# A change to a kernel

A Trainium2 kernel in raw Bass. Each change is traced through the code before it is run; then its result is given, and at the end why.

## The inputs

From the reference program:

~~~python
D_MODEL = 1024
BATCH = 1
SEQ = 512
DEPTH = 1
GRID_W = 64
N_HEADS = 16
HEAD_DIM = D_MODEL // N_HEADS
ATTN_WIDTH = N_HEADS * HEAD_DIM
WIN_ROWS = 8
WIN_COLS = 16
Q_COLS = 16
K_COLS = 32
N_CBLK = GRID_W // Q_COLS
LRU_WIDTH = D_MODEL
LRU_BLOCKS = 16
LRU_BLOCK = LRU_WIDTH // LRU_BLOCKS
LRU_C = 8.0
CONV_W = 4
CONV_LEFT = 2
D_FF = 2816
FFN_RES = 0.5
EPS = 1e-6
IN_WIDTH = 2 * LRU_WIDTH + 3 * ATTN_WIDTH + 2 * D_MODEL
DEPTH_2 = 2
HEAD_DIM_2 = 64
SC_WIDTH = 512
SC_TAPS = 3
DA_HEADS = 8
DA_WIDTH = DA_HEADS * HEAD_DIM_2
DA_PAIRS = ((128, 1), (512, 4), (2048, 16))
CC_WIDTH = 512
CC_TAPS = 31
SB_HEADS = 8
SB_WIDTH = SB_HEADS * HEAD_DIM_2
BLOCK_Q = 128
FFN_TAPS = 3
REL_BUCKETS = 32
REL_MAX_DIST = 2048
N_EVEN = (DEPTH_2 + 1) // 2
N_ODD = DEPTH_2 // 2
EVEN_IN = 3 * SC_WIDTH + 3 * DA_WIDTH
EVEN_MIX = SC_WIDTH + DA_WIDTH
ODD_IN = 2 * CC_WIDTH + 3 * SB_WIDTH
ODD_MIX = CC_WIDTH + SB_WIDTH
_drawn_inputs = setup_inputs
def setup_inputs(seed=0):
    out = dict(first_inputs(seed))
    for name, value in second_inputs(seed + 1).items():
        if name != "x":
            out[name + "_2"] = value
    return out
def setup_inputs(seed=0):
    import zlib
    import numpy as np
    out = dict(_drawn_inputs(seed))
    spreads = {}
    factors = {'norm_ffn1': 3.245,
     'norm_mix': 3.57,
     'q_norm': 8.0,
     'k_norm': 8.0,
     'rel_pos_bias': 14.614,
     'norm_ffn2': 13.157,
     'b_cc_2': 133.9,
     'ln_cc_b_2': 200.0,
     'b_ffn_conv_2': 123.933,
     'conv_b': 2.892,
     'norm_g_2': 18.804,
     'rel_bias_2': 63.088,
     'ln_cc_g_2': 64.0}
    for name, (base, spread) in spreads.items():
        noise = np.random.default_rng([zlib.crc32(name.encode()), seed]).standard_normal(out[name].shape)
        drawn = base * np.exp(spread * noise) if base else spread * noise
        out[name] = __import__('jax').numpy.asarray(drawn.astype(out[name].dtype))
    for name, factor in factors.items():
        out[name] = (out[name] * factor).astype(out[name].dtype)
    return out
~~~

## The kernel

This version passes the check below. Parts that the changes do not touch are left out, as marked.

~~~python
from collections import namedtuple
from contextlib import ExitStack
import numpy as np
import concourse.bass as bass
from concourse import mybir
P = 128
SEQ = 512
D = 1024
DT = D // P
FF = 2816
FT = FF // P
EPS = 1e-6
# ... lines 13 to 21 left out
TILES = 30
# ... lines 23 to 39 left out
def Names(**things):
    return namedtuple("Names", list(things))(**things)
def wait(eng, sem, value):
    if not (isinstance(value, int) and value <= 0):
        eng.wait_ge(sem, value)
# ... lines 45 to 50 left out
    def __init__(self, dram, bodies, per, K, early=False, extra=None, split=None, first=None, banks=None):
# ... lines 52 to 56 left out
        self.bank = {4: (0, 1, 2, 3), 5: (0, 1, 2, 3, 0), 6: (0, 1, 2, 3, 0, 1), 7: (0, 1, 2, 3, 0, 1, 2)}[per] if banks is None else banks
        self.n0 = Stream.units_before
        self.last, Stream.newest = Stream.newest, self
        self.early = 4 if early else 2
# ... lines 61 to 90 left out
def gated_recurrence_mixer(k, st, t, site):
    bank, S, free, scratch = k.bank, k.S, k.free, k.scratch
    N = st.bodies
    FIRST_BANK = (5, 6, 7, 0, 1, 2, 3)
# ... lines 95 to 123 left out
    M = k.sems("m1_", "evac gab_free zeroed sqk g2 g2p gth gelu qk_stat qk_rs qk_rr qkn conv gates gate_act t2_sqrt lru ix "
                      "v_tr v_ev scores biased negmax exps rden scaled p_tr p_ev pv bias_ready run_loaded gw_loaded "
                      "mask_loaded y1 gab yatt_used y_f y_hi y_ready hsum scaled0")
# ... lines 127 to 158 left out
    def evac(act, u, j):
# ... lines 160 to 167 left out
        if j == 0:
            wait(act, M.conv, 4 * u)
            act.activation(xr[:, 2:2 + SEQ], src, ACT.Copy).then_inc(M.evac, 1)
        elif j in (1, 2):
            wait(act, M.qkn, 2 * u)
            act.activation(qk[:, j - 1], src, ACT.Copy).then_inc(M.evac, 1)
        elif j == 3:
            wait(act, M.v_tr, 2 * u)
            act.activation(perm(vT[:]), rows_of(src), ACT.Copy).then_inc(M.evac, 1)
        elif j == 4:
            wait(act, M.gelu, 2 * u)
            act.activation(gr[:], src, ACT.Copy).then_inc(M.evac, 1)
# ... lines 180 to 188 left out
    def act_probT(act, p, s):
        act.wait_ge(M.p_tr, 4 * p + (s + 1))
        wait(act, M.pv, 4 * p + (s - 1))
        act.activation(probT[:, s % 2], bank[6][:], ACT.Copy).then_inc(M.p_ev, 1)
    def act_gates(act, p, d):
        wait(act, M.lru, 6 * p + (3 * d - 3))
        for g, dst in ((0, t2), (1, ti)):
# ... lines 196 to 206 left out
    def act(act, after):
        def body(p, units, tail):
# ... lines 209 to 220 left out
            for n in range(2):
                wait(act, M.hsum, p)
                act.wait_ge(M.evac, PER * p + (2 + n))
                act.activation(sqk[:, n], qk[:, n], ACT.Square).then_inc(M.sqk, 1)
# ... lines 225 to 231 left out
            if tail:
                act.wait_ge(M.y_f, p)
                act.activation(k.tile_of(k.H, site.y + p - 1), y[:], ACT.Copy).then_inc(M.y_hi, 1)
# ... lines 235 to 238 left out
            act.activation(g2[:], gr[:], ACT.Square).then_inc(M.g2, 1)
# ... lines 240 to 255 left out
            act.activation(v_tok[:, 0:4], bank[6][:].rearrange("p (a n) -> p a n", a=4), ACT.Copy).then_inc(M.v_ev, 1)
# ... lines 257 to 284 left out
        act.activation(k.tile_of(k.H, site.y + N - 1), y[:], ACT.Copy).then_inc(M.y_hi, 1)
    def dve_scores(dve, p, s):
# ... lines 287 to 290 left out
        hh, pr = s % 2, s // 2
# ... lines 292 to 306 left out
        both = prob[:, s % 2].rearrange("p (b n) -> p b n", b=2)
# ... lines 308 to 320 left out
    def dve_tail(dve, q):
        dve.wait_ge(M.pv, 4 * q + 4)
        dve.wait_ge(M.gab, 2 * q + 2)
        wait(dve, M.y_hi, q)
        wait(dve, M.y_ready, q)
# ... lines 326 to 329 left out
    def dve_low(dve, q):
        dve.wait_ge(M.y_hi, q + 1)
        dve.tensor_tensor(k.tile_of(k.L, site.y + q), y[:], k.tile_of(k.H, site.y + q).bitcast(F32), ALU.subtract)\
           .then_inc(M.y_ready, 1)
    def dve_scaled(dve, j):
# ... lines 335 to 340 left out
        dst = (xr[:, 2:2 + SEQ], qk[:, 0], qk[:, 1], None, gr[:], tha[:], thb[:])[j]
        dve.tensor_tensor(dst, src, by, ALU.mult).then_inc(M.evac if j < 5 else M.scaled0, 1)
# ... lines 343 to 417 left out
    def y_ready(pe):
        return lambda f: pe.wait_ge(M.y_ready, f + 1)
    early = (0, 1, 2, 3, 4, 5, 6)
# ... lines 421 to 443 left out
    def pe_pv_pair(pe, p, pr):
# ... lines 445 to 456 left out
        for l in last:
            l.then_inc(M.pv, 1)
# ... lines 459 to 533 left out
    def pool(pool):
# ... lines 535 to 570 left out
            pool.wait_ge(M.gab, 2 * p + 2)
            pool.tensor_tensor(y1[:], y1[:], gate_a[:], ALU.mult).then_inc(M.y1, 1)
        pool.wait_ge(M.mask_loaded, 16)
# ... lines 574 to 585 stand in the diff
    bank, S, scratch = k.bank, k.S, k.scratch
    N, PER = st.bodies, st.per
    FIRST_BANK = (5, 6, 7, 0, 1, 2)
# ... lines 589 to 608 left out
    M = k.sems("m2_", "evac cu cc yc yc_hi yc_low v_tr v_ev scores biased negmax exps rden scaled p_tr p_ev pv "
                      "bias_loaded tab_in tab_mm tab_sum tab_out y_f y_hi y_low")
    def load_params(act, u):
        wait(act, M.biased, 8 * u)
        for hh in range(2):
            src = bass.AP(tensor=t["dist_table"].tensor, offset=DIST * 2 * u + (DIST * hh + 1), ap=[[1, P], [1, SEQ]])
            act.dma_start(bias[:, hh], src).then_inc(M.bias_loaded, 16)
# ... lines 616 to 626 left out
    def evac(act, u, j):
# ... lines 628 to 633 left out
        if j in (0, 1):
            wait(act, M.scores, 8 * u)
            act.activation(qk[:, j], src, ACT.Copy, scale=0.125 if j == 0 else 1.0).then_inc(M.evac, 1)
        elif j == 2:
            wait(act, M.v_tr, u)
            act.activation(vT[:], src, ACT.Copy).then_inc(M.evac, 1)
        elif j == 3:
            wait(act, M.yc, u)
            act.activation(gb[:], src, ACT.Copy).then_inc(M.evac, 1)
        else:
            wait(act, M.cu, u)
            act.activation((gc, xa)[j - 4][:], src, ACT.Copy).then_inc(M.evac, 1)
# ... lines 646 to 650 left out
    def act_probT(act, p, s):
        w = score_tile(s // 2)
        act.wait_ge(M.p_tr, 8 * p + (s + 1))
        wait(act, M.pv, 8 * p + (s - 1))
        act.activation(probT[:, s % 2, 0:w], bank[T_BANK[s % 2]][:, 0:w], ACT.Copy).then_inc(M.p_ev, 1)
# ... lines 656 to 666 left out
    def act(act, after):
        def body(p, units, prev, tail):
# ... lines 669 to 691 left out
            if tail:
                act.wait_ge(M.y_f, p)
                act.activation(k.tile_of(k.H, site.y + p + 3), y[:], ACT.Copy).then_inc(M.y_hi, 1)
# ... lines 695 to 699 left out
            act.activation(v_tok[:], bank[6][:].rearrange("p (a n) -> p a n", a=4), ACT.Copy).then_inc(M.v_ev, 1)
# ... lines 701 to 713 left out
            act.activation(k.tile_of(k.H, site.y + p), yc[:], ACT.Copy).then_inc(M.yc_hi, 1)
# ... lines 715 to 727 left out
    def dve_scores(dve, p, s):
        hh, i = s % 2, s // 2
# ... lines 730 to 747 left out
    def dve_scaled(dve, j):
        dve.wait_ge(S.mm_done, st.done(0, j))
        dve.wait_ge(S.rstd_done, site.norm + 1)
        dst, src, by = (qk[:, 0], qk[:, 1], vT[:], gb[:], gc[:], xa[:])[j], bank[FIRST_BANK[j]][:], k.rstd_mix[:]
        if j == 0:
            dve.scalar_tensor_tensor(dst, src, 0.125, by, ALU.mult, ALU.mult).then_inc(M.evac, 1)
        else:
            dve.tensor_tensor(dst, src, by, ALU.mult).then_inc(M.evac, 1)
# ... lines 756 to 771 left out
    def dve(dve, after):
        def body(p, units, prev, tail):
# ... lines 774 to 787 left out
            if tail:
                dve.wait_ge(M.pv, 8 * p)
# ... lines 790 to 833 left out
    def y_ready(pe):
        return lambda f: pe.wait_ge(M.yc_low, f + 1) if f < 4 else pe.wait_ge(M.y_low, f - 3)
    early = (0, 1, 2, 4, 5, 6)
    def pe_score_pair(pe, p, i):
# ... lines 838 to 840 left out
        for hh in range(2):
            pe.matmul(bank[4 + hh][:, 0:score_tile(i)], qk[64 * hh:64 * hh + 64, 0, P * i:P * i + P],
                      qk[64 * hh:64 * hh + 64, 1, 0:score_tile(i)], start=True, stop=True).then_inc(M.scores, 1)
# ... lines 844 to 859 left out
    def pe_pv_pair(pe, p, i):
# ... lines 861 to 866 left out
        for l in last:
            l.then_inc(M.pv, 1)
    def v_ready(pe):
        return lambda f: pe.wait_ge(S.v_ready, site.v0 + f + 1)
    def pe(pe, c, after):
# ... lines 872 to 936 left out
            body(p, True, True, True)
        body(N - 1, False, True, True)
# ... lines 939 to 950 stand in the diff
    gp = scratch("m3", "gp", [2, PAD + SEQ])
    gpH = scratch("m3", "gpH", [2, PAD + SEQ], F32R)
    gpL = scratch("m3", "gpL", [2, PAD + SEQ], F32R)
    acc = scratch("m3", "acc", [2, SEQ])
    cv = scratch("m3", "cv", [4, SEQ])
    qk = scratch("m3", "qk", [2, SEQ])
    vT = scratch("m3", "vT", [SEQ])
    rest = scratch("m3", "rest", [2, SEQ])
    beta = scratch("m3", "beta", [4, SEQ])
    later = scratch("m3", "later", [2, SEQ + 2])
    awT = scratch("m3", "awT", [2, SEQ])
    v_tok = scratch("m3", "v_tok", [4, P])
    zeros = scratch("m3", "zeros", [SEQ])
    before = scratch("m3", "before", [P])
    beforeR = scratch("m3", "beforeR", [P], F32R)
    identR = scratch("m3", "identR", [P], F32R)
    ln_sq = scratch("m3", "ln_sq", [2, SEQ])
# ... lines 968 to 971 left out
    M = k.sems("m3_", "zeroed mask_loaded rounded ev_g ev_a ev_q ev_k ev_v ev_c sg gp gp_hi gp_lo cv r_tr r_ev v_tr v_ev "
                      "scores sig scan aw a_tr a_ev pv y_hi y_low ln_add ln_mean ln_c ln_sq ln_var ln_rs ln_g silu yc_hi "
# ... lines 974 to 979 stand in the diff
    def out_of(role, p):
        return unit_bank(at_unit[role, p])[:]
# ... lines 982 to 989 left out
    def act(act, after):
        def hi(n):
            if n < len(STICK_UNITS):
                k.split_hi(act, st, n // 4, n % 4)
            else:
                k.split_hi(act, after, 0, n - len(STICK_UNITS))
        def gate(p):
            act.wait_ge(M.ev_g, p + 1)
            act.activation(gs[:, p % 2], gs[:, p % 2], ACT.Sigmoid).then_inc(M.sg, 1)
        def gp_high(p):
# ... lines 1000 to 1005 left out
            act.activation(gpH[:, p % 2], gp[:, p % 2], ACT.Copy).then_inc(M.gp_hi, 1)
        def take_q(p):
            act.wait_ge(S.mm_done, unit_done("q", p))
            wait(act, M.scores, 8 * p)
            act.activation(qk[:, 0], out_of("q", p), ACT.Copy).then_inc(M.ev_q, 1)
        def take_v(p):
            act.wait_ge(S.mm_done, unit_done("v", p))
            wait(act, M.v_tr, p)
            act.activation(vT[:], out_of("v", p), ACT.Copy).then_inc(M.ev_v, 1)
        def tokens_v(p):
            act.wait_ge(M.v_tr, p + 1)
            wait(act, M.pv, 8 * p)
            for n in range(4):
                act.activation(v_tok[:, n], bank[3][:, P * n:P * n + P], ACT.Copy, scale=r_v[:, n:n + 1])\
                   .then_inc(M.v_ev, 1)
        def sig(p, i):
            w = score_tile(i)
            for hh in range(2):
                s = 2 * i + hh
                act.wait_ge(M.scores, 8 * p + s + 1)
                wait(act, M.scan, 8 * p + s - 1)
                act.activation(rest[:, hh, 0:w], bank[4 + hh][:, 0:w], ACT.Sigmoid, scale=r_neg[:, i:i + 1])\
                   .then_inc(M.sig, 1)
                wait(act, M.a_tr, 4 * p + i - 1)
                act.activation(beta[:, s % 4, 0:w], bank[4 + hh][:, 0:w], ACT.Sigmoid, scale=r_pos[:, i:i + 1])\
                   .then_inc(M.sig, 1)
        def take_awT(p, i):
            w = score_tile(i)
            act.wait_ge(M.a_tr, 4 * p + i + 1)
            wait(act, M.pv, 8 * p + 2 * i)
            if i < 2:
# ... lines 1037 to 1044 stand in the diff
        act.wait_ge(M.mask_loaded, 16)
        act.activation(beforeR[:], before[:], ACT.Copy).then_inc(M.rounded, 1)
        act.activation(identR[:], k.ident[:], ACT.Copy).then_inc(M.rounded, 1)
# ... lines 1048 to 1055 left out
        act.activation(r_v[:], strided, ACT.Copy).then_inc(M.r_ev, 1)
        act.activation(r_pos[:], strided, ACT.Copy, scale=0.125).then_inc(M.r_ev, 1)
        act.activation(r_neg[:], strided, ACT.Copy, scale=-0.125).then_inc(M.r_ev, 1)
# ... lines 1059 to 1109 left out
        take_awT(2, 1)
# ... lines 1111 to 1113 left out
        take_awT(2, 2)
# ... lines 1115 to 1117 left out
        take_awT(2, 3)
        hi(25)
        y_high(2)
        tokens_v(3)
        sig(3, 1)
        take_awT(3, 0)
        hi(26)
        hi(27)
        sig(3, 2)
        take_awT(3, 1)
# ... lines 1128 to 1139 stand in the diff
        act.activation(ln_sum[:], ln_sum[:], ACT.Exp, scale=-0.5).then_inc(M.ln_rs, 1)
        def silu(n):
            act.wait_ge(M.ln_g, n + 1)
            act.activation(cv[:, n], cv[:, n], ACT.Silu, bias=col("ln_cc_b_2", n)).then_inc(M.silu, 1)
        def yc_high(n):
# ... lines 1145 to 1157 stand in the diff
                k.split_lo(dve, st, n // 4, n % 4)
            else:
                k.split_lo(dve, after, 0, n - len(STICK_UNITS))
        def scaled(role, p, dst, done):
            dve.wait_ge(S.mm_done, unit_done(role, p))
            dve.wait_ge(S.rstd_done, site.norm + 1)
            dve.tensor_tensor(dst, out_of(role, p), k.rstd_mix[:], ALU.mult).then_inc(done, 1)
        def gate_and_a(p):
            wait(dve, M.gp, p - 1)
            scaled("g", p, gs[:, p % 2], M.ev_g)
            scaled("a", p, ar[:, p % 2], M.ev_a)
        def take_k(p):
            wait(dve, M.scores, 8 * p)
            scaled("k", p, qk[:, 1], M.ev_k)
        def gated(p):
# ... lines 1173 to 1179 stand in the diff
            dve.wait_ge(M.gp_hi, p + 1)
            if p >= 2:
                dve.wait_ge(S.mm_done, unit_done("c", p - 2))
            dve.tensor_tensor(gpL[:, p % 2], gp[:, p % 2], gpH[:, p % 2].bitcast(F32), ALU.subtract).then_inc(M.gp_lo, 1)
        def taps(p, first, last):
            for n in range(first, last):
# ... lines 1186 to 1203 stand in the diff
            w = score_tile(s // 2)
            dve.wait_ge(M.sig, 16 * p + 2 * s + 1)
            wait(dve, M.aw, 8 * p + s - 1)
            out = later[:, s % 2, SEQ - w:SEQ]
            dve.tensor_tensor_scan(out=out[:, ::-1], data0=rest[:, s % 2, 0:w][:, ::-1], data1=zeros[:, 0:w], initial=1.0,
                                   op0=ALU.mult, op1=ALU.add).then_inc(M.scan, 1)
        def aw(p, s):
            w = score_tile(s // 2)
            dve.wait_ge(M.sig, 16 * p + 2 * s + 2)
            dve.wait_ge(M.scan, 8 * p + s + 1)
            dve.tensor_tensor(beta[:, s % 4, 0:w], beta[:, s % 4, 0:w], later[:, s % 2, SEQ - w + 1:SEQ + 1], ALU.mult)\
               .then_inc(M.aw, 1)
        def weights(p, i):
            scan(p, 2 * i)
            scan(p, 2 * i + 1)
            aw(p, 2 * i)
            aw(p, 2 * i + 1)
        def y_lower(p):
            dve.wait_ge(M.y_hi, p + 1)
            dve.tensor_tensor(k.L[:, site.y + 4 + p], bank[7][:], k.H[:, site.y + 4 + p].bitcast(F32), ALU.subtract)\
               .then_inc(M.y_low, 1)
        def ln_adds(n):
            dve.wait_ge(M.ev_c, n + 1)
            wait(dve, M.ln_add, n - 1)
            dve.tensor_tensor(ln_sum[:], cv[:, 0] if n == 1 else ln_sum[:], cv[:, n], ALU.add).then_inc(M.ln_add, 1)
        gate_and_a(0)
        gate_and_a(1)
        dve.memset(gp[:, :, 0:PAD], 0.0).then_inc(M.zeroed, 1)
# ... lines 1232 to 1235 left out
        taps(0, 0, 3)
        lo(6)
        gp_low(0)
        taps(0, 3, 8)
        lo(7)
        take_k(0)
        taps(0, 8, 13)
        lo(8)
        taps(0, 13, 15)
        weights(0, 0)
        taps(0, 15, 18)
        lo(9)
# ... lines 1248 to 1254 stand in the diff
        weights(0, 2)
        taps(1, 0, 3)
        lo(11)
        gp_low(1)
        weights(0, 3)
        taps(1, 3, 6)
        lo(12)
        take_k(1)
        taps(1, 6, 13)
        lo(13)
        y_lower(0)
        weights(1, 0)
        taps(1, 13, 18)
# ... lines 1268 to 1274 stand in the diff
        weights(1, 2)
        taps(2, 0, 4)
        lo(16)
        gate_and_a(3)
        gp_low(2)
        weights(1, 3)
        taps(2, 4, 5)
        lo(17)
        taps(2, 5, 12)
        lo(18)
        take_k(2)
        y_lower(1)
# ... lines 1287 to 1293 stand in the diff
        with_pe_taps(1)
        weights(2, 1)
        gp_low(3)
        taps(3, 0, 2)
        lo(21)
        weights(2, 2)
        taps(3, 2, 6)
        lo(22)
        take_k(3)
        weights(2, 3)
        taps(3, 6, 9)
        lo(23)
        weights(3, 0)
        taps(3, 9, 15)
        lo(24)
        y_lower(2)
        lo(25)
        weights(3, 1)
        with_pe_taps(2)
        ln_adds(1)
        lo(26)
# ... lines 1315 to 1330 stand in the diff
               .then_inc(M.ln_g, 1)
        for n in range(4):
# ... lines 1333 to 1338 stand in the diff
    def pe(pe, c, after):
        taken = {"g": M.ev_g, "a": M.ev_a, "q": M.ev_q, "k": M.ev_k, "v": M.ev_v, "c": M.ev_c}
        def unit(n):
# ... lines 1342 to 1350 left out
            if role != "c":
                k.unit_product(pe, st, n // 4, n % 4, out, k.HL, site.u, True, True)
                return
# ... lines 1354 to 1364 stand in the diff
            if i == 0:
                pe.wait_ge(M.ev_q, p + 1)
                pe.wait_ge(M.ev_k, p + 1)
# ... lines 1368 to 1370 left out
            for hh in range(2):
                pe.matmul(bank[4 + hh][:, 0:w], qk[64 * hh:64 * hh + 64, 0, P * i:P * i + P],
                          qk[64 * hh:64 * hh + 64, 1, 0:w], start=True, stop=False)
            for hh in range(2):
                pe.matmul(bank[4 + hh][:, w - P:w], identR[:], beforeR[:], start=False, stop=True).then_inc(M.scores, 1)
        def v_tokens(p):
            pe.wait_ge(M.ev_v, p + 1)
            pe.wait_ge(M.r_ev, 3)
            wait(pe, M.a_ev, 8 * p)
# ... lines 1380 to 1382 left out
        def turned(p, i):
            w = score_tile(i)
            pe.wait_ge(M.aw, 8 * p + 2 * i + 2)
            wait(pe, M.a_ev, 8 * p + 2 * i)
            if i == 0:
                pe.wait_ge(M.ev_a, 2)
# ... lines 1389 to 1395 stand in the diff
        def pv(p, i):
            pe.wait_ge(M.a_ev, 8 * p + 2 * i + 2)
            if i == 0:
                pe.wait_ge(M.v_ev, 4 * p + 4)
                pe.wait_ge(M.ev_g, 2)
                wait(pe, M.y_low, p)
            for n in range(i + 1):
                last = [pe.matmul(bank[7][64 * hh:64 * hh + 64, P * i:P * i + P], v_tok[:, n, 64 * hh:64 * hh + 64],
# ... lines 1404 to 1413 stand in the diff
        for n in range(4):
            last = pe.transpose(bank[3][:, P * n:P * n + P], k.rstd_mix[:, P * n:P * n + P], k.ident[:])
# ... lines 1416 to 1422 left out
        turned(0, 0)
        unit(8)
        pv(0, 0)
        score(0, 2)
        turned(0, 1)
        unit(9)
        pv(0, 1)
        score(0, 3)
        turned(0, 2)
# ... lines 1432 to 1467 left out
        turned(2, 2)
        unit(21)
        pv(2, 2)
        turned(2, 3)
        score(3, 0)
        unit(22)
        pv(2, 3)
        v_tokens(3)
        score(3, 1)
        turned(3, 0)
        unit(23)
        pv(3, 0)
        score(3, 2)
        turned(3, 1)
        pe.wait_ge(M.ev_v, 4)
        fill(2)
        pv(3, 1)
        score(3, 3)
# ... lines 1486 to 1506 stand in the diff
    Stream.loads_before = [0] * 5
    GU1 = Stream(t["w_ffn1_gu"], FT // 2, 4, 8)
    DN1 = Stream(t["w_ffn1_down"], 4, 4, 11)
    IN1 = Stream(t["w_in"], 8, 7, 8)
    OUT1 = Stream(t["w_out"], 2, 4, 8, early=True)
# ... lines 1512 to 1514 left out
    OUT2 = Stream(t["w_out_even_2"], 2, 4, 8, early=True, split=(2, 3, 0, 1))
# ... lines 1516 to 1518 left out
    OUT3 = Stream(t["w_out_odd_2"], 2, 4, 8, early=True, split=(2, 3, 0, 1))
    GU4 = Stream(t["w_up_2b"], FT // 2, 4, 8, extra=18, first=(2, 3, None, None))
    DN4 = Stream(t["w_down_2b"], 4, 4, 11, split=(0, 1, 2, 1))
    with ExitStack() as ctx:
# ... lines 1523 to 1532 left out
        H = at("H", [TILES, SEQ], H0, F32R)
        L = at("L", [TILES, SEQ], L0, F32R)
# ... lines 1535 to 1544 left out
        ones_half = at("ones_half", [P], o + 384)
# ... lines 1546 to 1579 left out
        bank = [ctx.enter_context(nc.psum_tensor(f"bank{b}", [P, 512], F32)) for b in range(8)]
        def sems(prefix, names):
            return Names(**{n: ctx.enter_context(nc.semaphore(prefix + n)) for n in names.split()})
        S = sems("", "consts gains hi_done lo_done mm_done sq_done ssq_done sq2_done ssq2_done stat_done rs_done rstd_done"
                     " uh_done u_ready vf_done vh_done v_ready gate_ev silu_done conv_done prod_done ah_done"
                     " a_ready proj_ev x_upd post_t down_t small out_done acc_done lam_exp held_dve held_pool"
                     " part_done part_ev part_sq part_sum part_stat part_rs part_rstd part_g part_t part_x")
# ... lines 1587 to 1599 left out
        def site(st, u, norm, u0, by, lead, stat_bank, stat_after, rstd, post=None, mix=None, v=None, v0=None, y=None,
                 scratch=None):
# ... lines 1602 to 1625 left out
        def split_hi(act, st, i, j):
            wait(act, S.mm_done, st.before("split", i, j))
            act.wait_ge(raw_loaded[st.raw[j]], st.loaded(i, j))
            act.activation(split_at(st, i, j)[0], raw_at(st, j), ACT.Copy).then_inc(S.hi_done, 1)
        def split_lo(dve, st, i, j):
            dve.wait_ge(S.hi_done, st.done(i, j))
            w_h, w_l = split_at(st, i, j)
            dve.tensor_tensor(w_l, raw_at(st, j), w_h.bitcast(F32), ALU.subtract).then_inc(S.lo_done, 1)
        def products(pe, st, i, j, out, rhs, k0, ks, start, stop):
            xh, xl = rhs
            for k in ks:
                w_h, w_l = (w[:, k * P:(k + 1) * P] for w in split_at(st, i, j))
                pe.matmul(out, w_h, xh[:, k0 + k], start=start and k == ks[0], stop=False)
                pe.matmul(out, w_h, xl[:, k0 + k], start=False, stop=False)
                last = pe.matmul(out, w_l, xh[:, k0 + k], start=False, stop=stop and k == ks[-1])
            return last
        def unit_product(pe, st, i, j, out, rhs, k0, start, stop, ready=None):
            pe.wait_ge(S.lo_done, st.done(i, j))
            if ready is None:
                products(pe, st, i, j, out, rhs, k0, range(st.K), start, stop).then_inc(S.mm_done, 1)
# ... lines 1646 to 1678 left out
        def square_tile(act, q, m, src, odd):
            wait(act, S.ssq_done, 8 * q + m - 1)
            act.activation(square[:, odd], src, ACT.Square).then_inc(S.sq_done, 1)
# ... lines 1682 to 1688 left out
        def root(act, c, on, dst):
# ... lines 1690 to 1692 left out
            act.activation(dst[:], rs[:], ACT.Exp, scale=-0.5).then_inc(S.rstd_done, 1)
            c.norms += 1
        def scaled_hi(act, site, n):
            act.activation(tile_of(H, site.u + n), tile_of(xT, n), ACT.Copy, scale=site.gain(n)).then_inc(S.uh_done, 1)
        def scaled_lo(dve, site, n):
            dve.wait_ge(S.uh_done, site.u0 + 1 + n)
            dve.scalar_tensor_tensor(tile_of(L, site.u + n), tile_of(xT, n), site.gain(n),
                                     tile_of(H, site.u + n).bitcast(F32), ALU.mult, ALU.subtract).then_inc(S.u_ready, 1)
        def enter_act(act, c, site):
# ... lines 1702 to 1708 left out
            for n in range(DT):
# ... lines 1710 to 1712 left out
                act.activation(square[:, n % 2], xT[:, n], ACT.Square).then_inc(S.sq2_done, 1)
# ... lines 1714 to 1745 left out
        def normal_act(act, site, lo, hi):
            for n in range(lo, hi):
                act.wait_ge(S.vf_done, site.v0 + n + 1)
                act.activation(H[:, site.v + n], hf[:, n % 2], ACT.Copy).then_inc(S.vh_done, 1)
# ... lines 1750 to 1780 left out
        def ffn_act(act, c, site, ab, conv, after):
# ... lines 1782 to 1795 left out
            def up(i, b):
                act.wait_ge(S.prod_done, f0 + 2 * i + b + 1)
                act.activation(tile_of(H, ab + 2 * i + b), prod[:, b], ACT.Copy).then_inc(S.ah_done, 1)
# ... lines 1799 to 1826 left out
        def ffn_dve(dve, c, site, ab, conv, after):
# ... lines 1828 to 1838 left out
            def taps(i, b):
                if conv is None:
                    return
                w, _ = conv
                acc0 = v0 + b + 1
                dve.wait_ge(S.acc_done, acc0 + 2 * i)
                for n, shift in enumerate((1, 2)):
                    if n:
                        dve.wait_ge(S.conv_done, 2 * (acc0 - 1) + 1 + 4 * i)
                    dve.scalar_tensor_tensor(silu_g[:, b, shift:], gate_s[:, b, 0:SEQ - shift],
                                             colr(w, (2 - shift) * FT + 2 * i + b), silu_g[:, b, shift:], ALU.mult,
                                             ALU.add).then_inc(S.conv_done, 1)
# ... lines 1851 to 1876 left out
            if site.lead == 4:
# ... lines 1878 to 1880 left out
                taps(0, 1)
# ... lines 1882 to 1885 left out
                taps(1, 0)
# ... lines 1887 to 1892 left out
            split_lo(dve, after, 0, 0)
            gate(i, 1)
            low(i, 0)
            taps(i, 1)
            split_lo(dve, after, 0, 1)
            product(i, 1)
# ... lines 1899 to 1908 stand in the diff
                for j in range(4):
                    m, part = j // upm, j % upm
                    per = 4 // upm
# ... lines 1912 to 1918 stand in the diff
                        last.then_inc(S.mm_done, 1)
                    else:
                        unit_product(pe, st, i, j, bank[m][:], (H, L), ab + part * st.K, part == 0, part == upm - 1,
                                     (lambda k: ready(part * st.K + k)) if first and m == 0 else None)
            if late is None:
                pe.wait_ge(S.prod_done, FT * c.ffns - 1)
            body(0, True)
            with pe.Fori(1, st.bodies - (1 if nxt.st is None else 0)) as i:
                body(i, False)
            if nxt.st is None:
                parts_pe(pe, c, st, ab)
            elif nxt.post is not None:
                column_sum(pe, c, 4, False)
                keep_busy(pe, 18, 7)
            c.projs += 1
        HALVES = (slice(0, HALF_T), slice(HALF_T, SEQ))
        def last_split(st, i, j):
            return (lastH[:], lastL[:]) if j == 3 else split_at(st, i, j)
        def parts_pe(pe, c, st, ab):
# ... lines 1938 to 1942 left out
            for h, cols_h in enumerate(HALVES):
                for m in range(2):
# ... lines 1945 to 1947 left out
                    for j in (2 * m, 2 * m + 1):
                        if h == 0:
                            pe.wait_ge(S.lo_done, st.done(i, j))
                        w_h, w_l = last_split(st, i, j)
# ... lines 1952 to 1961 left out
        def parts_act(act, c, st, nxt):
# ... lines 1963 to 1967 left out
            for j in range(4):
                if j == 3:
                    act.wait_ge(S.mm_done, st.n0)
                    act.wait_ge(raw_loaded[st.raw[j]], st.loaded(i, j))
                    act.activation(lastH[:], raw_at(st, j), ACT.Copy).then_inc(S.hi_done, 1)
# ... lines 1973 to 1993 left out
        def parts_dve(dve, c, st, nxt):
            i, q = st.bodies - 1, c.projs + 1
            for j in range(4):
# ... lines 1997 to 2001 left out
                if j == 1:
                    dve.wait_ge(S.mm_done, st.done(i - 1, 3))
                    dve.tensor_tensor(mixT[:, nxt.mix + DT - 3], bank[1][:], rstd[:], ALU.mult).then_inc(S.proj_ev, 1)
# ... lines 2005 to 2027 left out
        def proj_act(act, c, st, nxt, meanwhile):
# ... lines 2029 to 2032 left out
            def squares(i, j):
                if j % upm == upm - 1:
# ... lines 2035 to 2037 left out
                    if nxt.post is None:
                        wait(act, S.ssq_done, 8 * q + n - 1)
                        scaled_hi(act, nxt, n)
                        act.activation(square[:, m % 2], tile_of(xT, n), ACT.Square).then_inc(S.sq_done, 1)
# ... lines 2042 to 2070 left out
        def proj_dve(dve, c, st, scale, nxt, meanwhile):
# ... lines 2072 to 2075 left out
            def take(i, j):
# ... lines 2077 to 2082 left out
                if nxt.post is not None and ffn_rstd:
                    dve.tensor_tensor(tile_of(mixT, nxt.mix + n), src, rstd[:], ALU.mult).then_inc(S.proj_ev, 1)
                elif nxt.post is not None:
                    dve.tensor_copy(tile_of(mixT, nxt.mix + n), src).then_inc(S.proj_ev, 1)
# ... lines 2087 to 2122 left out
            elif ffn_rstd:
                add_square(dve, q, DT - 2, 0)
                dve.wait_ge(S.mm_done, st.done(st.bodies - 1, 3))
                dve.tensor_tensor(mixT[:, nxt.mix + DT - 1], bank[per - 1][:], rstd[:], ALU.mult).then_inc(S.proj_ev, 1)
                add_square(dve, q, DT - 1, 1)
            else:
                add_square(dve, q, DT - 2, 0)
                add_square(dve, q, DT - 1, 1)
                dve.tensor_copy(mixT[:, nxt.mix + DT - 1], bank[per - 1][:]).then_inc(S.proj_ev, 1)
            c.downs += ffn_rstd and nxt.post is None
            c.projs += 1
        k = Names(bank=bank, S=S, free=free, scratch=scratch, sems=sems, load_unit=load_unit, split_hi=split_hi,
# ... lines 2135 to 2206 left out
        def _(dve):
# ... lines 2208 to 2250 left out
            for n, (kind, *rest) in enumerate(phases):
                if kind == "ffn":
                    ffn_dve(dve, c, rest[0], rest[1], conv_cols(rest[2]), phases[n + 1][1])
                elif kind == "proj":
                    proj_dve(dve, c, rest[0], rest[2], rest[3], small_constants if n == 1 else None)
                    if rest[3].st is not None:
                        enter_dve(dve, c, rest[3])
                else:
                    mixers[rest[1]].dve(dve, rest[2])
        @block.tensor
        def _(pe):
# ... lines 2262 to 2264 left out
            for kind, *rest in phases:
                if kind == "ffn":
                    ffn_pe(pe, c, rest[0])
# ... lines 2268 to 2277 stand in the diff
        def _(pool):
            c = Tally()
            for kind, *rest in phases:
                if kind == "mix":
                    mixers[rest[1]].pool(pool)
# ... lines 2283 to 2285 left out
def shape_constants():
    heads1 = np.zeros((P, P), np.float32)
    heads1[:64, :64] = heads1[64:, 64:] = 1.0 / 64
    win = np.full((P, 3, 256), NEG, np.float32)
# ... lines 2290 to 2307 left out
    before = np.where(np.arange(P)[None, :] < np.arange(P)[:, None], 0.0, NEG).astype(np.float32)
# ... lines 2309 to 2312 left out
def laid_out(x):
# ... lines 2314 to 2331 left out
    out["cols"] = np.ascontiguousarray(np.concatenate(pieces, 1))
    out["xT"] = np.ascontiguousarray(x["x"][0].T.reshape(DT, P, SEQ).swapaxes(0, 1))
    gates = np.zeros((8, P, 4, P), np.float32)
# ... lines 2335 to 2338 left out
    rpb = np.zeros((16, RPB_DR, RPB_W), np.float32)
    rpb[:, :, 16:16 + RPB_DC] = x["rel_pos_bias"][0]
    out["rpb"] = np.ascontiguousarray(rpb.reshape(16, -1)[:, ::-1])
# ... lines 2342 to 2344 left out
    out["w_in"] = np.ascontiguousarray(interleaved(x["w_in"][0][:, MIX1_ORDER], 7))
    out["w_out"] = units(x["w_out"][0], 8)
    out["w_ffn2_gu"] = interleaved(x["w_ffn2_gu"][0], 2)
    out["w_ffn2_down"] = units(x["w_ffn2_down"][0], 11)
    out["w_in_even_2"] = interleaved(x["w_in_even_2"][0][:, MIX2_ORDER], 6)
# ... lines 2350 to 2358 stand in the diff
    out["w_out_odd_2"] = units(x["w_out_odd_2"][0], 8)
    for layer, name in enumerate("ab"):
        out[f"w_up_2{name}"] = interleaved(x["w_up_2"][layer], 2)
        out[f"w_down_2{name}"] = units(x["w_down_2"][layer], 11)
    return out
def kernel(**inputs):
    import concourse.bacc as bacc
    from concourse.bass_utils import run_bass_kernel_spmd
    arrays = laid_out({name: np.asarray(a) for name, a in inputs.items()})
# ... lines 2368 to 2374 left out
    return np.ascontiguousarray(y.transpose(2, 1, 0).reshape(1, SEQ, D))
~~~

## The check

Each version is built for the chip and then run in the instruction-level simulator with its race detector on. The run must end, and the outputs must be finite and agree with the reference within bounds. A version can fail by a data race, a semaphore race, a deadlock, NaN or inf, wrong values, a read of memory that it has not written, or a refusal by the build. The simulator fills memory that was never written with NaN and refuses most reads of bytes that still belong to an earlier tile. The race detector takes semaphore waits and drains, with what follows from them, as order. Queue order serves between TensorE's matmuls and transposes, except in the row-tile case below; on another engine it does not order a compute instruction's write after an earlier compute instruction's read, whatever the distance. It also counts as data races, when nothing orders them, two engines on one PSUM bank and 32-partition quadrant, reads included; two matmuls from different row tiles of one tiling mode into one bank and quadrant; and two Pool instructions in which different Q7 cores both read or both write the same 16 partitions, the cores being counted from each operand's start partition. A wait on an engine's compute instruction covers its earlier compute instructions. Most reads of SBUF or PSUM bytes last written under another tensor's name are refused, padding included.

## Change 1, to the kernel above

~~~diff
--- before.py
+++ after.py
@@ -574,12 +574,13 @@
         body(0)
         with pool.Fori(1, N) as p:
             body(p)
-    return Names(sp=sp, act=act, dve=dve, pe=pe, pool=pool, y_ready=y_ready, late=(7,))
+    return Names(sp=sp, act=act, dve=dve, pe=pe, pool=pool, y_ready=y_ready, late=(7,), outer=0)
 STICK_UNITS = (("a", 0), ("g", 0), ("a", 1), ("g", 1), ("q", 0), ("k", 0), ("v", 0), ("a", 2), ("g", 2), ("q", 1), ("k", 1),
                ("v", 1), ("c", 0), ("a", 3), ("g", 3), ("q", 2), ("k", 2), ("v", 2), ("c", 1), ("q", 3), ("k", 3), ("v", 3),
                ("c", 2), ("c", 3))
 CC_TAPS = 31
-VE_TAPS = CC_TAPS - 8
+PE_TAPS = (6, 6, 6, 8)
+VE_TAPS = tuple(CC_TAPS - n for n in PE_TAPS)
 def score_tile(i):
     return P * (i + 1)
 def conv_attention_mixer(k, st, t, site):
@@ -939,12 +940,13 @@
         body(N, False, False, True)
     def pool(pool):
         pass
-    return Names(sp=sp, act=act, dve=dve, pe=pe, pool=pool, y_ready=y_ready, late=(3, 7))
+    return Names(sp=sp, act=act, dve=dve, pe=pe, pool=pool, y_ready=y_ready, late=(3, 7), outer=0)
 def stick_mixer(k, st, t, site):
     bank, S, scratch, col = k.bank, k.S, k.scratch, k.col
     at_unit = {unit: n for n, unit in enumerate(STICK_UNITS)}
     FIRST_BANK = (4, 5, 6, 7)
-    PAD, SUMS = CC_TAPS - 1, VE_TAPS + 1
+    PAD = CC_TAPS - 1
+    SUMS = tuple(sum(n + 1 for n in VE_TAPS[:p]) for p in range(5))
     k.free("m3", site.scratch)
     gs = scratch("m3", "gs", [2, SEQ])
     ar = scratch("m3", "ar", [2, SEQ])
@@ -974,6 +976,10 @@
                       "yc_low")
     def unit_bank(n):
         return bank[FIRST_BANK[n] if n < 4 else (1, 0, 2)[(n - 4) % 3]]
+    def turned_bank(p, i, hh):
+        return bank[6 if hh == 0 else 4 if (p, i) == (3, 3) else 3]
+    def squared(n):
+        return (ln_sq, gs)[n // 2][:, n % 2]
     def unit_done(role, p):
         n = at_unit[role, p]
         return st.done(n // 4, n % 4)
@@ -1037,8 +1043,8 @@
                 act.activation(awT[:, :, 0:w], bank[6][:, 0:2 * w].rearrange("p (h n) -> p h n", h=2), ACT.Copy)\
                    .then_inc(M.a_ev, 2)
             else:
-                for hh, b in enumerate((6, 3)):
-                    act.activation(awT[:, hh, 0:w], bank[b][:, 0:w], ACT.Copy).then_inc(M.a_ev, 1)
+                for hh in range(2):
+                    act.activation(awT[:, hh, 0:w], turned_bank(p, i, hh)[:, 0:w], ACT.Copy).then_inc(M.a_ev, 1)
         def y_high(p):
             act.wait_ge(M.pv, 8 * p + 8)
             act.activation(k.H[:, site.y + 4 + p], bank[7][:], ACT.Copy).then_inc(M.y_hi, 1)
@@ -1128,12 +1134,9 @@
         sig(3, 3)
         act.preload_act_table_set(NORM_TABLES)
         take_awT(3, 2)
-        take_awT(3, 3)
         for n in range(4):
             act.wait_ge(M.ln_c, n + 1)
-            wait(act, M.ln_var, n - 1)
-            act.activation(ln_sq[:, n % 2], cv[:, n], ACT.Square).then_inc(M.ln_sq, 1)
-        y_high(3)
+            act.activation(squared(n), cv[:, n], ACT.Square).then_inc(M.ln_sq, 1)
         act.wait_ge(M.ln_var, 4)
         act.activation(ln_sum[:], bank[5][:], ACT.Ln, bias=k.eps_col[:]).then_inc(M.ln_rs, 1)
         act.wait_ge(M.ln_rs, 1)
@@ -1145,13 +1148,15 @@
             act.wait_ge(M.silu, n + 1)
             act.activation(k.H[:, site.y + n], cv[:, n], ACT.Copy).then_inc(M.yc_hi, 1)
         silu(0)
+        yc_high(0)
+        take_awT(3, 3)
         silu(1)
-        yc_high(0)
+        yc_high(1)
         silu(2)
-        yc_high(1)
+        yc_high(2)
         silu(3)
-        yc_high(2)
         yc_high(3)
+        y_high(3)
     def dve(dve, after):
         def lo(n):
             if n < len(STICK_UNITS):
@@ -1173,7 +1178,7 @@
             dve.wait_ge(M.sg, p + 1)
             dve.wait_ge(M.ev_a, p + 1)
             if p >= 2:
-                dve.wait_ge(M.cv, SUMS * (p - 1))
+                dve.wait_ge(M.cv, SUMS[p - 1])
                 dve.wait_ge(M.gp_lo, p - 1)
             dve.tensor_tensor(gp[:, p % 2, PAD:PAD + SEQ], gs[:, p % 2], ar[:, p % 2], ALU.mult).then_inc(M.gp, 1)
         def gp_low(p):
@@ -1186,18 +1191,18 @@
                 w, src, dst = col("w_cc_2", 4 * n + p), gp[:, p % 2, n:n + SEQ], acc[:, n % 2]
                 if n == 0:
                     dve.wait_ge(M.gp, p + 1)
-                wait(dve, M.cv, SUMS * p + n - 1)
+                wait(dve, M.cv, SUMS[p] + n - 1)
                 if n < 2:
-                    wait(dve, M.cv, SUMS * p)
+                    wait(dve, M.cv, SUMS[p])
                     dve.tensor_scalar(dst, src, w, None, ALU.mult).then_inc(M.cv, 1)
                 else:
                     dve.scalar_tensor_tensor(dst, src, w, dst, ALU.mult, ALU.add).then_inc(M.cv, 1)
         def both(p):
-            dve.wait_ge(M.cv, SUMS * p + VE_TAPS)
+            dve.wait_ge(M.cv, SUMS[p] + VE_TAPS[p])
             dve.tensor_tensor(cv[:, p], acc[:, 0], acc[:, 1], ALU.add).then_inc(M.cv, 1)
         def with_pe_taps(p):
             dve.wait_ge(S.mm_done, unit_done("c", p))
-            dve.wait_ge(M.cv, SUMS * (p + 1))
+            dve.wait_ge(M.cv, SUMS[p + 1])
             dve.scalar_tensor_tensor(cv[:, p], out_of("c", p), col("b_cc_2", p), cv[:, p], ALU.add, ALU.add)\
                .then_inc(M.ev_c, 1)
         def scan(p, s):
@@ -1248,7 +1253,7 @@
         taps(0, 18, 20)
         weights(0, 1)
         gated(1)
-        taps(0, 20, VE_TAPS)
+        taps(0, 20, VE_TAPS[0])
         both(0)
         lo(10)
         gate_and_a(2)
@@ -1268,7 +1273,7 @@
         lo(14)
         with_pe_taps(0)
         weights(1, 1)
-        taps(1, 18, VE_TAPS)
+        taps(1, 18, VE_TAPS[1])
         both(1)
         lo(15)
         gated(2)
@@ -1287,7 +1292,7 @@
         taps(2, 12, 17)
         lo(19)
         weights(2, 0)
-        taps(2, 17, VE_TAPS)
+        taps(2, 17, VE_TAPS[2])
         both(2)
         lo(20)
         gated(3)
@@ -1315,16 +1320,18 @@
         taps(3, 15, 19)
         weights(3, 2)
         ln_adds(2)
-        taps(3, 19, VE_TAPS)
+        taps(3, 19, VE_TAPS[3])
         both(3)
-        lo(27)
         with_pe_taps(3)
         ln_adds(3)
-        weights(3, 3)
+        scan(3, 6)
         dve.wait_ge(M.ln_mean, 1)
         for n in range(4):
             dve.tensor_tensor(cv[:, n], cv[:, n], bank[4][:], ALU.subtract).then_inc(M.ln_c, 1)
-        y_lower(3)
+        scan(3, 7)
+        aw(3, 6)
+        aw(3, 7)
+        lo(27)
         dve.wait_ge(M.ln_rs, 2)
         for n in range(4):
             dve.scalar_tensor_tensor(cv[:, n], cv[:, n], col("ln_cc_g_2", n), ln_sum[:], ALU.mult, ALU.mult)\
@@ -1333,6 +1340,7 @@
             dve.wait_ge(M.yc_hi, n + 1)
             dve.tensor_tensor(k.L[:, site.y + n], cv[:, n], k.H[:, site.y + n].bitcast(F32), ALU.subtract)\
                .then_inc(M.yc_low, 1)
+        y_lower(3)
     def y_ready(pe):
         return lambda f: pe.wait_ge(M.yc_low, f + 1) if f < 4 else pe.wait_ge(M.y_low, f - 3)
     early = (4, 5, 6)
@@ -1354,11 +1362,11 @@
             pe.wait_ge(S.lo_done, st.done(n // 4, n % 4))
             pe.wait_ge(M.gp_lo, p + 1)
             w_h, w_l = k.split_at(st, n // 4, n % 4)
-            for m in range(8):
-                wm, xm = slice(m * P, m * P + P), slice(VE_TAPS + m, VE_TAPS + m + SEQ)
+            for m in range(PE_TAPS[p]):
+                wm, xm = slice(m * P, m * P + P), slice(VE_TAPS[p] + m, VE_TAPS[p] + m + SEQ)
                 pe.matmul(out, w_h[:, wm], gpH[:, p % 2, xm], start=m == 0, stop=False)
                 pe.matmul(out, w_h[:, wm], gpL[:, p % 2, xm], start=False, stop=False)
-                last = pe.matmul(out, w_l[:, wm], gpH[:, p % 2, xm], start=False, stop=m == 7)
+                last = pe.matmul(out, w_l[:, wm], gpH[:, p % 2, xm], start=False, stop=m == PE_TAPS[p] - 1)
             last.then_inc(S.mm_done, 1)
         def score(p, i):
             w = score_tile(i)
@@ -1389,7 +1397,7 @@
             if i == 2:
                 pe.wait_ge(M.v_ev, 4 * p + 4)
             for hh in range(2):
-                dst = bank[6][:, w * hh:w * hh + w] if i < 2 else bank[(6, 3)[hh]][:, 0:w]
+                dst = bank[6][:, w * hh:w * hh + w] if i < 2 else turned_bank(p, i, hh)[:, 0:w]
                 for n in range(i + 1):
                     last = pe.transpose(dst[:, P * n:P * n + P], beta[:, (2 * i + hh) % 4, P * n:P * n + P], k.ident[:])
             last.then_inc(M.a_tr, 1)
@@ -1404,10 +1412,10 @@
                                   awT[:, hh, P * n:P * n + P], start=n == 0, stop=n == i) for hh in range(2)]
             for l in last:
                 l.then_inc(M.pv, 1)
-        def fill(j):
-            for f in early:
+        def fill(j, tiles=early):
+            for f in tiles:
                 y_ready(pe)(f)
-            k.proj_start(pe, after, j, site.y, early)
+            k.proj_start(pe, after, j, site.y, tiles, tiles[0] == early[0])
         k.first_products(pe, c, site, [bank[b][:] for b in FIRST_BANK])
         unit(4)
         pe.wait_ge(S.rstd_done, site.norm + 1)
@@ -1486,21 +1494,22 @@
         turned(3, 2)
         pe.wait_ge(M.ev_c, 3)
         fill(1)
+        pv(3, 2)
         pe.wait_ge(M.ln_add, 3)
         pe.wait_ge(M.sig, 62)
         pe.matmul(bank[4][:], k.ones_half[:], ln_sum[:], start=True, stop=True).then_inc(M.ln_mean, 1)
-        pv(3, 2)
-        turned(3, 3)
         pe.wait_ge(M.ev_c, 4)
-        fill(0)
+        fill(0, early[:2])
         for n in range(4):
             pe.wait_ge(M.ln_sq, n + 1)
-            pe.matmul(bank[5][:], k.ones_half[:], ln_sq[:, n % 2], start=n == 0, stop=n == 3).then_inc(M.ln_var, 1)
+            pe.matmul(bank[5][:], k.ones_half[:], squared(n), start=n == 0, stop=n == 3).then_inc(M.ln_var, 1)
+        fill(0, early[2:])
+        turned(3, 3)
+        fill(3)
         pv(3, 3)
-        fill(3)
     def pool(pool):
         pass
-    return Names(sp=sp, act=act, dve=dve, pe=pe, pool=pool, y_ready=y_ready, late=(7, 0, 1, 2, 3))
+    return Names(sp=sp, act=act, dve=dve, pe=pe, pool=pool, y_ready=y_ready, late=(0, 1, 2, 3, 7), outer=2)
 def build(nc, t):
     Stream.units_before = 0
     Stream.newest = None
@@ -1899,10 +1908,10 @@
             low(i, 1)
             c.ffns += 1
             c.convs += conv is not None
-        def proj_start(pe, st, j, ab, ks):
+        def proj_start(pe, st, j, ab, ks, start=True):
             pe.wait_ge(S.lo_done, st.done(0, j))
-            products(pe, st, 0, j, bank[j][:], (H, L), ab, ks, True, False)
-        def proj_pe(pe, c, st, ab, ready, late, nxt):
+            products(pe, st, 0, j, bank[j][:], (H, L), ab, ks, start, False)
+        def proj_pe(pe, c, st, ab, ready, late, outer, nxt):
             upm = 2 if st.K == 11 else 1
             p0 = 8 * c.projs
             def body(i, first):
@@ -1912,7 +1921,12 @@
                     if part == 0 and not first:
                         pe.wait_ge(S.proj_ev, p0 + per * i + (m + 1 - per))
                     if first and late is not None:
-                        for k in late:
+                        if j == 0:
+                            for k in late[:outer]:
+                                ready(k)
+                                for n in range(4):
+                                    products(pe, st, 0, n, bank[n][:], (H, L), ab, (k,), False, False)
+                        for k in late[outer:]:
                             if j == 0:
                                 ready(k)
                             last = products(pe, st, 0, j, bank[m][:], (H, L), ab, (k,), False, k == late[-1])
@@ -2268,10 +2282,10 @@
                 elif kind == "proj":
                     if rest[4] is None:
                         proj_pe(pe, c, rest[0], rest[1], lambda f: pe.wait_ge(S.a_ready, FT * (c.ffns - 1) + f + 1), None,
-                                rest[3])
+                                0, rest[3])
                     else:
                         mixer = mixers[rest[4]]
-                        proj_pe(pe, c, rest[0], rest[1], mixer.y_ready(pe), mixer.late, rest[3])
+                        proj_pe(pe, c, rest[0], rest[1], mixer.y_ready(pe), mixer.late, mixer.outer, rest[3])
                 else:
                     mixers[rest[1]].pe(pe, c, rest[2])
         @block.gpsimd
@@ -2350,9 +2364,9 @@
     out["w_out_even_2"] = units(x["w_out_even_2"][0], 8)
     w_odd = units(x["w_in_odd_2"][0], 8)
     taps = np.zeros((4, P, 8, P), np.float32)
-    for n in range(8):
-        for p in range(4):
-            np.fill_diagonal(taps[p, :, n], x["w_cc_2"][0, VE_TAPS + n, p * P:p * P + P])
+    for p in range(4):
+        for n in range(PE_TAPS[p]):
+            np.fill_diagonal(taps[p, :, n], x["w_cc_2"][0, VE_TAPS[p] + n, p * P:p * P + P])
     taps = taps.reshape(4, P, 8 * P)
     out["w_in_odd_2"] = np.ascontiguousarray(
         np.stack([taps[p] if role == "c" else w_odd[4 * "agqkv".index(role) + p] for role, p in STICK_UNITS]))
~~~

### Trace

1. Hunks in order.
- Mixer 1 and 2 return `outer=0`.
- `PE_TAPS = (6, 6, 6, 8)`, so `VE_TAPS = (25, 25, 25, 23)`; `SUMS` becomes cumulative.
- `turned_bank` sends (3,3), hh=1 to bank 4; `squared(n)` uses `ln_sq` then `gs`.
- ACT: `take_awT` uses `turned_bank`; `take_awT(3, 3)` moves after `yc_high(0)`, `y_high(3)` moves to the end, and the `ln_var, n - 1` wait is dropped.
- DVE: `SUMS` and `VE_TAPS` are indexed; `weights(3,3)` is split around the `ln_c` loop; `lo(27)` and `y_lower(3)` move later.
- PE: tap counts change; `fill` takes tiles; `fill(0)` is split in two; `pv(3,2)` moves before `ln_mean`; `turned(3,3)` and `fill(3)` move.
- `late=(0,1,2,3,7)`, `outer=2`; `proj_start` gains `start`; `proj_pe` gains `outer`; the host taps array follows.

2. Tap counts. SUMS = (0, 26, 52, 78, 102). Unit 0 issues taps 0..24 (25 increments) plus `both`, which makes 26 = SUMS[1]. Unit 3 issues 23+1 = 24, reaching 102 = SUMS[4]. `taps` at n=2, p=1 waits 26+1 = 27, which is tap 0's own increment, the last writer of `acc[:, 0]`. For n<2 the wait on SUMS[p] covers `both(p-1)`, which read `acc`. The calls `taps(0,20,25)`, `taps(1,18,25)`, `taps(2,17,25)` and `taps(3,19,23)` leave no gap after the earlier ranges. `gated(3)` waits `SUMS[2]` = 52, the end of unit 1, which shares slot 1. Consistent.

3. PE taps. For p=0, m runs 0..5 and xm starts at 25..30; 30+512 = 542 = PAD+SEQ, in bounds. For p=3, m runs 0..7 and xm starts at 23..30. `stop` falls on the last m. The host writes tap `VE_TAPS[p] + n` on diagonal n, the same index. The columns `col("w_cc_2", 4*n+p)` are now read up to n=24. The packing of `cols` is left out, so whether it holds taps 23 and 24 is not shown; the lines elsewhere that used `VE_TAPS` as an integer are changed in the diff.

4. Could `squared(2)` writing `gs[:, 0]` race with a reader? `gated(2)` and `gated(3)` on DVE read `gs`. ACT waits `M.ln_c` ≥ 3, an increment of a later DVE instruction, and a wait covers that engine's earlier ones. The ACT sigmoid writes were consumed by `gated`, so they are ordered too. PE reads `gs` after `ln_sq` ≥ n+1, under the name just written, and in the same fp32 default as `ln_sq`. With four distinct slots, the removed wait on `ln_var` protected nothing that still exists. No hazard.

5. Bank 4. The scores of (3,3) are read by sig increments 61 and 62; `pe.wait_ge(M.sig, 62)` precedes `ln_mean`. DVE reads bank 4 in the four `ln_c` subtractions. `turned(3,3)` then transposes into banks 6 and 4, after `M.aw` ≥ 24+8 = 32; `aw(3,7)` follows the `ln_c` loop on DVE, so those reads are covered. ACT reads bank 4 after a_tr 16. Later PE work follows `pv(3,3)`, which waits a_ev 32. No concurrent pair remains on this bank.

6. Bank 3. `take_awT(3,2)` reads bank 3 as its a_ev 30 increment. `turned(3,3)` waits `a_ev` ≥ 8·3+6 = 30, and `fill(3)` comes after it on PE. So `fill(3)` can start while `take_awT(3,3)` is pending, since that one reads only banks 6 and 4. This is what the bank change serves.

7. Bank 5. `ln_var` starts after `ln_sq` ≥ 1, and ACT issued both reads of `sig(3,3)` before that square, so they are covered. The Ln reads after `ln_var` 4.

8. Bank 0. Unit 23 (c,3) lands in (1,0,2)[19%3] = bank 0. `ev_c` ≥ 4 precedes `fill(0, early[:2])`. The first call gives `tiles[0] == early[0]`, so start=True at k=4. The second has tiles (6,), so start=False, and it accumulates. In between, PE writes only bank 5, so no `first_mm` lands in bank 0; the Trainium skill's PSUM page says such a flag clears bits over its own bank alone. The sum is kept.

9. Order of the split scan. `scan(3,6)` waits sig 61 and aw 29; `scan(3,7)` waits sig 63 and aw 30, the latter being `aw(3,5)`, last reader of `later[:, 1]`. `aw(3,6)` waits sig 62 and scan 31; `aw(3,7)` waits sig 64 and scan 32. Same order of increments as before.

10. Does the `ln_c` loop still see a complete `cv`? `ln_mean` waits ln_add 3, and `ln_adds(3)` waits ev_c 4, so all four tiles are done.
In-place `ln_g` follows ln_rs 2, which ACT issues after the squares that read `cv`. Closed.

11. Cycle search across ACT, DVE, PE.
- PE `pv(3,2)` needs a_ev 30 from `take_awT(3,2)`, which needs a_tr 15 (`turned(3,2)`, earlier on PE) and pv 28 (`pv(3,1)`, earlier).
- `ln_mean` needs ln_add 3, from DVE work before its ln_mean wait. `fill(1)` and `fill(0)` need only lo(25) and lo(24), issued earlier than `with_pe_taps(3)`.
- DVE then does `ln_c`, `scan(3,7)`, the aw pair and `lo(27)`; sig 64 comes from ACT before its ln_c wait, and hi(27) is earlier still.
- ACT squares, PE `ln_var`, ACT Ln and Exp, DVE `ln_g`, ACT `silu(0)` and `yc_high(0)` follow in turn.
- ACT `take_awT(3,3)` needs a_tr 16: PE `turned(3,3)` depends on aw 32 and on y_low 3 (`y_lower(2)`, early). It also needs pv 30, given by `pv(3,2)`.
- PE `fill(3)` needs `lo(27)`, which precedes DVE's ln_rs wait. `pv(3,3)` needs a_ev 32 from ACT. `y_high(3)` needs pv 32 and is ACT's last; `y_lower(3)` is DVE's last.
No loop.

12. `proj_pe` for mixer 3. At j=0 the loop takes k=0, then 1, waits yc_low 1 and 2, and for each adds into banks 0..3 with start=False. All four banks were started by `fill`, and each `fill` waited `lo_done` for its j. Then late[2:] = (2,3,7): ready waits yc_low 3, 4 and y_low 4; k=7 carries stop and `last`. Tiles 4, 5, 6 + 0, 1 + 2, 3, 7 are eight, each once per bank. `mm_done` rises only after each bank's final product, so no evacuation or split-slot reuse is early. For mixers 1 and 2, `late[:0]` is empty and the old path remains. The feed-forward call passes `None, 0, rest[3]`, matching the signature.

13. Bank 7 and the y tiles. `y_high(3)` reads after pv 32, `y_lower(3)` reads after y_hi 4, and PE leaves banks 0..3 only after y_low 4 through `ready(7)`. Writes of H tiles 0..3 follow ln_g, behind `mm_done` for unit c,3, so any unit reads of overlaid tiles are over.

14. Weighing. No fault was met. The riskiest new access is the transpose into bank 4 after the mean was read there; `pe.wait_ge(M.aw, 8 * p + 2 * i + 2)` at 32 closes it. The residual doubt is the unseen packing of `cols`. The forecast is a pass.

Verdict before the run: it passes the check (chance of passing: 88 in 100).

### Result

The version passed the check. It also gave the right result on a Trainium2 chip.

## Why change 1 passed

A near version failed with a data race:

~~~text
PsumBankConflict: PSUM bank conflict (core 0): Activation READ(bank3) and the earlier PE WRITE(bank3) both use PSUM bank 3, partitions 0-31, and nothing orders them: the earlier instruction is PE instruction #8593 and engine Activation is only synchronized with PE instructions through #8584.
Prior Instruction I-11965 :  PE Matmult out=[dt.float32@bank3_set:[[512, 128], [1, 512]]] in=[dt.float32r@H_50_set+7168:[[15360, 128], [1, 512]], dt.float32r@wL_56_set+1792:[[4224, 128], [1, 128]]] start_tensor_calc=False stop_tensor_calc=False tile_size=(128, 128) tile_position=(0, 0) 
[cut]
~~~

From that version to this one:

~~~diff
--- before.py
+++ after.py
@@ -977,4 +977,6 @@
     def unit_bank(n):
         return bank[FIRST_BANK[n] if n < 4 else (1, 0, 2)[(n - 4) % 3]]
+    def turned_bank(p, i, hh):
+        return bank[6 if hh == 0 else 4 if (p, i) == (3, 3) else 3]
     def squared(n):
         return (ln_sq, gs)[n // 2][:, n % 2]
@@ -1042,6 +1044,6 @@
                    .then_inc(M.a_ev, 2)
             else:
-                for hh, b in enumerate((6, 3)):
-                    act.activation(awT[:, hh, 0:w], bank[b][:, 0:w], ACT.Copy).then_inc(M.a_ev, 1)
+                for hh in range(2):
+                    act.activation(awT[:, hh, 0:w], turned_bank(p, i, hh)[:, 0:w], ACT.Copy).then_inc(M.a_ev, 1)
         def y_high(p):
             act.wait_ge(M.pv, 8 * p + 8)
@@ -1396,5 +1398,5 @@
                 pe.wait_ge(M.v_ev, 4 * p + 4)
             for hh in range(2):
-                dst = bank[6][:, w * hh:w * hh + w] if i < 2 else bank[(6, 3)[hh]][:, 0:w]
+                dst = bank[6][:, w * hh:w * hh + w] if i < 2 else turned_bank(p, i, hh)[:, 0:w]
                 for n in range(i + 1):
                     last = pe.transpose(dst[:, P * n:P * n + P], beta[:, (2 * i + hh) % 4, P * n:P * n + P], k.ident[:])
~~~

The place most easily broken is the bank that holds the second head of the last transposed tile. `take_awT(3, 3)` now sits after `yc_high(0)`, while PE issues `turned(3, 3)`, then `fill(3)`, then `pv(3, 3)`. `fill(3)` is `products(pe, st, 0, j, bank[j][:], ...)` with j=3, so it writes bank 3. Before it PE waits on `lo_done` and the y tiles, and on nothing from `take_awT(3, 3)`; the wait `M.a_ev` ≥ 32 stands in `pv(3, 3)`, after the fill.

`turned_bank` keeps this right: for (3, 3) and hh=1 it returns bank 4, so ACT reads banks 6 and 4 while PE fills bank 3. The earlier bank 3 read, `take_awT(3, 2)`, is covered because `turned(3, 3)` waits `a_ev` ≥ 30. Bank 4's mean was read by the four `ln_c` subtractions, ahead of `aw(3, 7)`, which `turned(3, 3)` awaits at `M.aw` ≥ 32.

The near version used `enumerate((6, 3))` and `bank[(6, 3)[hh]]`. Its message has an Activation read of bank 3 unordered with an earlier PE matmul into bank 3 with `H` and `wL` operands: very likely `fill(3)` against `take_awT(3, 3)`. The message and the skill's PSUM page give the rule: two engines on one bank and quadrant need an order.

The trace in hindsight. The forecast was right. Step 6 decided it: `fill(3)` may run while `take_awT(3,3)` is pending, since that copy reads "only banks 6 and 4". The near version's collision on bank 3 bears this out. Step 5 supplied the other half, bank 4 being free after `aw` 32.

Step 11 has a loose claim, true only within the mixer: "`y_high(3)` needs pv 32 and is ACT's last". In the printed code `yc_high(3)` and then `y_high(3)` end only the mixer's printed ACT sequence, as `y_lower(3)` does on DVE; ACT and DVE go on to the projection phase. The absence of a loop does not depend on it. Step 11 is also false where it says that `fill(1)` and `fill(0)` "need only lo(25) and lo(24)": `fill` first calls `y_ready` for its tiles, so they also wait for `M.y_low` up to 3. `y_lower(2)` gives that earlier on DVE than `with_pe_taps(3)`, so there is still no loop.

Step 3 left open the packing of `cols`, which is left out; the pass settles that taps 23 and 24 are there.

To carry over. When a PSUM read is moved later on one engine, list what PE writes between the producing transpose and its next wait on that reader; any write into the same bank and quadrant needs another bank or a wait.
